# A change to a kernel

A Trainium2 kernel in raw Bass. Each change is traced through the code before it is run; then its result is given, and at the end why.

## The inputs

From the reference program:

~~~python
D_MODEL = 1024
BATCH = 1
SEQ = 128
DEPTH = 2
DEC_BATCH = 1
DEC_SEQ = 256
PAST_LEN = 128
GRID_W = 64
N_MIXERS = 2
N_ATTN_LAYERS = (DEPTH + 1) // 2
N_FOURIER_LAYERS = DEPTH // 2
N_HEADS = 8
HEAD_DIM = 64
V_DIM = 2 * HEAD_DIM
Q_WIDTH = N_HEADS * 2 * HEAD_DIM
K_WIDTH = N_HEADS * 2 * HEAD_DIM
V_WIDTH = N_HEADS * V_DIM
QKV_WIDTH = Q_WIDTH + K_WIDTH + V_WIDTH
ROPE_BASE = 10000.0
Q_BLOCK = 128
N_FOURIER_GROUPS = 8
FOURIER_GROUP_DIM = D_MODEL // N_FOURIER_GROUPS
N_EXPERT_GROUPS = 4
EXPERTS_PER_GROUP = 8
N_EXPERTS = N_EXPERT_GROUPS * EXPERTS_PER_GROUP
D_EXPERT = 256
TOP_K_IN_GROUP = 2
N_MOD = 6
LN_EPS = 1e-5
DEEPNORM_ALPHA = (2.0 * DEPTH) ** 0.25
DEEPNORM_BETA = (8.0 * DEPTH) ** -0.25
kernel_name = "hybrid_diffattn_fnet_hmoe_diffusion_step"
_drawn_inputs = setup_inputs
def setup_inputs(seed: int = 0) -> dict:
    key = jax.random.key(seed)
    ks = jax.random.split(key, 24)
    f32 = jnp.float32
    d = D_MODEL
    def nrm(k, shape, scale):
        return jax.random.normal(k, shape, f32) * scale
    return {
        "x_prompt": nrm(ks[0], (BATCH, SEQ, d), 1.0),
        "x_sample": nrm(ks[1], (DEC_BATCH, DEC_SEQ, d), 1.0),
        "cache_k": nrm(ks[2], (DEC_BATCH, N_ATTN_LAYERS, PAST_LEN, N_HEADS, 2 * HEAD_DIM), 1.0),
        "cache_v": nrm(ks[3], (DEC_BATCH, N_ATTN_LAYERS, PAST_LEN, N_HEADS, V_DIM), 1.0),
        "c": nrm(ks[4], (DEC_BATCH, d), 1.0),
        "c_ctx": nrm(ks[5], (d,), 1.0),
        "w_ada": nrm(ks[6], (DEPTH, d, N_MOD * d), d ** -0.5),
        "b_ada": nrm(ks[7], (DEPTH, N_MOD * d), 0.02),
        "ln_gain": 1.0 + nrm(ks[8], (DEPTH, 2, d), 0.02),
        "ln_bias": nrm(ks[9], (DEPTH, 2, d), 0.02),
        "w_qkv": nrm(ks[10], (N_ATTN_LAYERS, d, QKV_WIDTH), d ** -0.5),
        "w_attn_out": nrm(ks[11], (N_ATTN_LAYERS, V_WIDTH, d), V_WIDTH ** -0.5 * DEEPNORM_BETA),
        "lambda_q1": nrm(ks[12], (N_ATTN_LAYERS, HEAD_DIM), 0.1),
        "lambda_k1": nrm(ks[13], (N_ATTN_LAYERS, HEAD_DIM), 0.1),
        "lambda_q2": nrm(ks[14], (N_ATTN_LAYERS, HEAD_DIM), 0.1),
        "lambda_k2": nrm(ks[15], (N_ATTN_LAYERS, HEAD_DIM), 0.1),
        "subln_gain": 1.0 + nrm(ks[16], (N_ATTN_LAYERS, V_DIM), 0.02),
        "w_fourier_out": nrm(ks[17], (N_FOURIER_LAYERS, d, d), d ** -0.5 * DEEPNORM_BETA),
        "w_router_group": nrm(ks[18], (DEPTH, d, N_EXPERT_GROUPS), d ** -0.5),
        "w_router_expert": nrm(ks[19], (DEPTH, d, N_EXPERTS), d ** -0.5),
        "w_expert_gate": nrm(ks[20], (DEPTH, N_EXPERTS, d, D_EXPERT), d ** -0.5),
        "w_expert_up": nrm(ks[21], (DEPTH, N_EXPERTS, d, D_EXPERT), d ** -0.5),
        "w_expert_down": nrm(ks[22], (DEPTH, N_EXPERTS, D_EXPERT, d), D_EXPERT ** -0.5 * DEEPNORM_BETA),
    }
def setup_inputs(seed=0):
    import zlib
    import numpy as np
    out = dict(_drawn_inputs(seed))
    spreads = {}
    factors = {'lambda_q1': 3.578, 'lambda_q2': 8.0, 'lambda_k2': 3.019, 'subln_gain': 5.857}
    for name, (base, spread) in spreads.items():
        noise = np.random.default_rng([zlib.crc32(name.encode()), seed]).standard_normal(out[name].shape)
        drawn = base * np.exp(spread * noise) if base else spread * noise
        out[name] = __import__('jax').numpy.asarray(drawn.astype(out[name].dtype))
    for name, factor in factors.items():
        out[name] = (out[name] * factor).astype(out[name].dtype)
    return out
~~~

## The kernel

This version passes the check below. Parts that the changes do not touch are left out, as marked.

~~~python
import math
from contextlib import ExitStack
import numpy as np
import concourse.bass as bass
from concourse import mybir
F32 = mybir.dt.float32
I32 = mybir.dt.int32
U32 = mybir.dt.uint32
ALU = mybir.AluOpType
ACT = mybir.ActivationFunctionType
AX = mybir.AxisListType.X
P = 128
D = 1024
KC = D // P
TILES = 3
TOK = TILES * P
HEADS = 8
HD = 64
NMOD = 6
GROUPS, PER_GROUP = 4, 8
EXPERTS = GROUPS * PER_GROUP
FE = 256
CAP = 64
PAIRS = EXPERTS // 2
PASSES = TOK // CAP
NLOG = GROUPS + EXPERTS
SLOTS = 4
SLOT = 6 * D
EPS = 1e-5
ALPHA = (2.0 * 2) ** 0.25
LAM_INIT = 0.8 - 0.6 * math.exp(0.0)
SCALE = HD ** -0.5
INVALID = 4096
ADA_UNITS = NMOD * D // 512
# ... lines 35 to 47 stand in the diff
DMAS = {"ada": 1, "qkv": 3, "out": 1, "expert": 2}
# ... lines 49 to 101 left out
class Memory:
    def __init__(self, nc, ctx):
# ... lines 104 to 108 left out
        self.hT = sb("hT", [P, KC, TOK])
# ... lines 110 to 112 left out
        self.wr = sb("wr", [P, 2, KC, NLOG])
        self.cond = sb("cond", [2 * KC, P])
        self.silu = sb("silu", [P, KC, 32])
        self.col = sb("col", [P, 2, 2, 4, 2])
        self.lams = sb("lams", [P, 8])
        self.gain8 = sb("gain8", [P, P])
        self.stats = sb("stats", [P, TILES, 2, 6])
        self.mv = sb("mv", [P, TILES, 2])
        self.rstd = sb("rstd", [P, TILES])
# ... lines 122 to 128 left out
        self.rs_v = sb("rs_v", [P, TILES])
        self.rs_t = sb("rs_t", [P, TILES])
# ... lines 131 to 143 left out
        self.qkv = [view(9 * b, TILES * QK_W).rearrange("p (t n) -> p t n", t=TILES) for b in range(2)]
# ... lines 145 to 162 left out
        self.L = small(TILES, NLOG)
# ... lines 164 to 175 left out
        self.tmp = view(0, TILES * D).rearrange("p (t n) -> p t n", t=TILES)
        self.U = view(0, TILES * KC * 2 * P).rearrange("p (t g n) -> p t g n", t=TILES, g=KC)
        self.dft = view(24, NDFT)
        self.gates = view(30, 2 * D).rearrange("p (i n) -> p i n", i=2)
        self.gb = view(38, 2 * D).rearrange("p (i n) -> p i n", i=2)
# ... lines 181 to 185 left out
        self.O = [view(22 + 4 * b, D) for b in range(2)]
        self.Y = view(0, TILES * 2 * D).rearrange("p (t k n) -> p t k n", t=TILES, k=2)
        self.psum = ctx.enter_context(nc.psum_tensor("psum", [P, 8 * 512], F32))
        self.bank = [self.psum[:, 512 * b:512 * b + 512] for b in range(8)]
        self.fT = self.h[:, :, :].rearrange("p t n -> p (t n)").rearrange("p (k n) -> p k n", k=KC)
    def const(self, name):
        return self.rows[:, _C[name][0]:_C[name][1]]
    def unit(self, n):
        return self.ring[:, n % SLOTS, :]
def bc(ap, shape):
    return ap.to_broadcast(shape)
def build(nc, A):
    ctx = ExitStack()
    with ctx:
        mem = Memory(nc, ctx)
        bank = mem.bank
# ... lines 202 to 209 left out
        cond_in, rows_in, router_in, x_in, lam_in, ctx_in, ints_in = (
# ... lines 211 to 215 left out
        ada_ps, ada_done = sem("ada_ps"), sem("ada_done")
        col_ps, col_done = sem("col_ps"), sem("col_done")
        norm_ready = sem("norm_ready")
        t8_ps, t8_act, t8_dve = sem("t8_ps"), sem("t8_act"), sem("t8_dve")
# ... lines 220 to 225 left out
        gate_ps, gate_sb = sem("gate_ps"), sem("gate_sb")
        proj_ps, proj_used = sem("proj_ps"), sem("proj_used")
        gb_in, gb_used = sem("gb_in"), sem("gb_used")
        rows_ps = sem("rows_ps")
        turn_ps, turn_lo, turn_hi = sem("turn_ps"), sem("turn_lo"), sem("turn_hi")
        y_scaled = sem("y_scaled")
        logits_ps, route_in, route_out, pos_ps, msum_done = (
            sem(n) for n in ("logits_ps", "route_in", "route_out", "pos_ps", "msum_done"))
# ... lines 234 to 236 left out
        four_ps, four_act, four_dve = sem("four_ps"), sem("four_act"), sem("four_dve")
# ... lines 238 to 241 left out
        dve_chain, act_chain, pool_chain = sem("dve_chain"), sem("act_chain"), sem("pool_chain")
# ... lines 243 to 246 left out
        main = [moe_sems(f"main{l}") for l in range(2)]
        extra = moe_sems("extra")
        def passes(eng, l, S, first, body, start=None):
            eng.wait_ge(words_done, l + 1)
            with eng.Fori(0, 2) as half:
                word = eng.value_load(mem.words[0:1, bass.ds(half, 1)], min_val=0, max_val=(1 << 24) - 1)
                with eng.Fori(0, PAIRS // 4) as it:
                    for b in range(2):
# ... lines 255 to 257 left out
                        with eng.If(times > 0):
                            with eng.Fori(0, times) as r:
                                body(n, b, r + 1, eng.snap(further[eng]))
                                eng.reg_add(further[eng], further[eng], 1)
                        if start is not None:
# ... lines 263 to 270 stand in the diff
        def wait_used(eng, n):
            kind, l, u = UNITS[n]
            if kind == "ada":
                eng.wait_ge(ada_ps, ADA_ORDER.index(n) + 1)
# ... lines 275 to 283 stand in the diff
                    eng.wait_ge(y_in[t], 16 * (l + 1))
        def wait_turn(eng, use, t):
            eng.wait_ge(turn_lo, TILES * use + t + 1)
            eng.wait_ge(turn_hi, TILES * use + t + 1)
        def wait_t8(eng, use):
            eng.wait_ge(t8_act, 4 * (use + 1))
            eng.wait_ge(t8_dve, 4 * (use + 1))
# ... lines 291 to 359 left out
        def _(pool):
            chain = [0]
            def link(ins):
                chain[0] += 1
                ins.then_inc(pool_chain, 1)
                pool.wait_ge(pool_chain, chain[0])
# ... lines 366 to 414 left out
            for l in range(2):
# ... lines 416 to 426 left out
                def first(n, b, it):
# ... lines 428 to 437 left out
        def _(pe):
# ... lines 439 to 446 stand in the diff
                    for j in range(4):
                        last = pe.matmul(out[32 * j:32 * j + 32, 0:P], mem.silu[:, k, :],
                                         w[:, k, P * j:P * j + P], start=(k == 0), stop=(k == KC - 1))
                last.then_inc(ada_ps, 1)
                count["ada"] += 1
# ... lines 452 to 455 left out
            def t8(src):
                for k in range(KC):
                    for t in range(TILES):
                        last = pe.transpose(bank[k][:, P * t:P * t + P], src[:, t, P * k:P * k + P], ident)
                    last.then_inc(t8_ps, 1)
            def turn(t, banks):
                for c in range(KC):
                    last = pe.transpose(bank[banks[c // 4]][:, P * (c % 4):P * (c % 4) + P],
                                        mem.h[:, t, P * c:P * c + P], ident)
                    if c % 4 == 3:
                        last.then_inc(turn_ps, 1)
            def spread(l, vec, i, banks):
                for half in range(2):
                    for j in range(4):
                        last = pe.matmul(banks[half][:, P * j:P * j + P],
# ... lines 471 to 502 stand in the diff
                for k in range(KC):
                    last = pe.matmul(bank[i % 2][:, 0:384], mem.hT[:, k, P * t:P * t + P],
# ... lines 505 to 520 left out
            def scores(g):
# ... lines 522 to 526 left out
                lo, hi = (0, P) if t == 0 else (P, TOK + P)
# ... lines 528 to 538 left out
            def pv(g):
# ... lines 540 to 547 left out
                for c, rhs in enumerate(v):
# ... lines 549 to 558 stand in the diff
                        head_transposes(g // 3)
                    if u < 4:
                        qkv_group(u, s)
                    if u >= 1:
# ... lines 563 to 576 stand in the diff
            def gt(S, n):
# ... lines 578 to 583 left out
                last.then_inc(S["gt_ps"], 1)
# ... lines 585 to 616 left out
            def mlp(l):
                S, base = main[l], MOE_BASE[l]
                def first(n, b, it):
# ... lines 620 to 634 left out
                    down(extra, k, b, slots, [])
# ... lines 636 to 671 stand in the diff
                        last = pe.matmul(bank[1][:, EXPERTS * t:EXPERTS * t + EXPERTS],
                                         mem.const("tri" if s == t else "ones"), mem.Msum[:, s, :],
                                         start=(s == 0), stop=(s == t))
                for s in range(TILES):
                    last = pe.matmul(bank[1][:, EXPERTS * TILES:EXPERTS * (TILES + 1)], mem.const("ones"),
                                     mem.Msum[:, s, :], start=(s == 0), stop=(s == TILES - 1))
# ... lines 678 to 695 stand in the diff
                        pe.wait_ge(chan_act if n % 2 == 0 else chan_dve, (n - 4) // 2 + 1)
                    for i in range(2):
                        last = pe.matmul(bank[(0, 1, 3, 4)[n % 4]][:, 256 * i:256 * i + 256],
# ... lines 699 to 706 stand in the diff
            over_channels(0)
# ... lines 708 to 714 left out
            for g in range(KC):
                out = bank[5 + g % 2]
                if g >= 2:
                    pe.wait_ge(four_act if g % 2 == 0 else four_dve, (g - 2) // 2 + 1)
# ... lines 719 to 724 left out
                last.then_inc(four_ps, 1)
# ... lines 726 to 754 stand in the diff
                nc.scalar.copy(mem.gates[:, i, :], mem.psum[:, 512 * banks:512 * banks + D]).then_inc(gate_sb, 1)
            def load_norm(idx):
                if idx >= 1:
                    act.wait_ge(gb_used, idx)
                for i, name in enumerate(("ln_gain", "ln_bias")):
                    act.dma_start(mem.gb[:, i, :], A[name][idx // 2, idx % 2].partition_broadcast(P)).then_inc(gb_in, 16)
            for i, src in enumerate((A["c_ctx"].rearrange("(k p) -> k p", p=P),
                                     A["c"].rearrange("b (k p) -> (b k) p", p=P))):
                act.dma_start(mem.cond[KC * i:KC * i + KC, :], src).then_inc(cond_in, 16)
# ... lines 764 to 775 left out
            act.dma_start(mem.ctxk, A["cache_k"][0, 0].rearrange("s h d -> s (h d)")).then_inc(ctx_in, 16)
            act.dma_start(mem.ctxv, A["cache_v"][0, 0].rearrange("s h d -> s (h d)")).then_inc(ctx_in, 16)
            for l in range(2):
                act.dma_start(mem.wr[:, l, :, 0:GROUPS], A["w_router_group"][l].rearrange("(p k) n -> p k n", p=P)
                              ).then_inc(router_in, 16)
# ... lines 781 to 787 stand in the diff
                for s in range(6):
                    g = 6 * (u - 1) + s
                    if u >= 1 and s % 3 == 0:
                        act.wait_ge(qkT_ps, g // 3 + 1)
                        nc.scalar.copy(mem.qT, bank[3][:, 0:TOK]).then_inc(qT_sb, 1)
                    if u >= 1:
                        w = P if g % 3 == 0 else TOK
                        act.wait_ge(nb_done, g + 1)
                        for j in range(2):
                            nc.scalar.activation(mem.p[g % 2][j][:, 0:w], bank[5 + j][:, 0:w], ACT.Exp,
                                                 bias=mem.nb[:, g % 2, j:j + 1], scale=SCALE,
# ... lines 799 to 805 stand in the diff
                            act.wait_ge(kv_stored[u % 2], 32)
                        nc.scalar.copy(mem.qkv[u % 2][:, t, 384 * half:384 * half + 384],
                                       bank[i % 2][:, 0:384]).then_inc(qkv_sb, 1)
            t8_evict(T8_O)
            def gt_evict(S, n, b):
                act.wait_ge(S["gt_ps"], n + 1)
# ... lines 812 to 816 left out
            def o_evict(S, n, b):
                act.wait_ge(S["d_ps"], n + 1)
                act.wait_ge(S["o_free"], n + 1)
                nc.scalar.copy(mem.O[b][:, 0:512], bank[5]).then_inc(S["o_act"], 1)
# ... lines 821 to 823 left out
            def expert_input(l):
                for t in range(TILES):
# ... lines 826 to 838 stand in the diff
                              t_dram[l].rearrange("(r p n) o -> p r (n o)", r=PASSES, p=P)).then_inc(table_in, 16)
            def mlp(l):
                S = main[l]
                act.sem_inc(S["o_act"], 1)
                def first(n, b, it):
# ... lines 844 to 859 left out
                for t in range(TILES):
                    act.wait_ge(y_in[t], 16 * (l + 1))
                    nc.scalar.activation(mem.Y[:, t, 0, :], mem.Y[:, t, 0, :], ACT.Copy,
# ... lines 863 to 878 stand in the diff
            for g in range(0, KC, 2):
                act.wait_ge(four_ps, g + 1)
# ... lines 881 to 887 stand in the diff
                act.wait_ge(x_done, t + 1)
# ... lines 889 to 892 left out
        def _(dve):
# ... lines 894 to 896 left out
            def mark(ins):
                chain[0] += 1
                ins.then_inc(dve_chain, 1)
# ... lines 900 to 907 stand in the diff
                    link(V.tensor_tensor(t, y, y, ALU.mult))
                    link(V.scalar_tensor_tensor(out=t, in0=t, scalar=-0.5, in1=v, op0=ALU.mult, op1=ALU.mult))
                    link(V.scalar_tensor_tensor(out=y, in0=t, scalar=1.5, in1=y, op0=ALU.add, op1=ALU.mult))
            def tile_stats(t):
# ... lines 912 to 931 stand in the diff
                                       scalar=1.0 if u // 2 in (1, 4) else 0.0, in1=src,
                                       op0=ALU.add, op1=ALU.add).then_inc(ada_done, 1)
            def columns(l):
# ... lines 935 to 951 stand in the diff
            finish_stats(last)
            normalised()
            dve.wait_ge(bias_in, 16 * 2)
            for u in range(4):
# ... lines 956 to 962 stand in the diff
                                       scale=1.0, scalar=0.0, op0=ALU.mult, op1=ALU.add,
# ... lines 964 to 990 left out
            def head_norm(g):
# ... lines 992 to 999 left out
                if t == TILES - 1:
                    link(V.tensor_scalar(mem.rs_v[:, :], mem.ss[:, :], EPS, None, ALU.add))
                    inverse_sqrt(mem.rs_y[:, :])
                    for i in range(TILES):
                        oi = mem.h[:, i, P * head:P * head + P]
# ... lines 1005 to 1011 stand in the diff
# ... lines 1012 to 1015 left out
                    if g >= 1:
# ... lines 1017 to 1024 stand in the diff
            head_norm(STEPS - 1)
            t8_evict(T8_O)
            def post_norm(idx, last):
                finish_stats(last)
                dve.wait_ge(gb_in, 32 * (idx + 1))
                scaled, out = [None] * TILES, [None] * TILES
                def scale(t):
                    scaled[t] = mark(V.scalar_tensor_tensor(out=mem.x[:, t, :], in0=mem.x[:, t, :],
                                                            scalar=mem.mv[:, t, 0:1], in1=mem.gb[:, 0, :],
                                                            op0=ALU.subtract, op1=ALU.mult))
                def shift(t):
                    dve.wait_ge(dve_chain, scaled[t])
                    ins = V.scalar_tensor_tensor(out=mem.x[:, t, :], in0=mem.x[:, t, :],
                                                 scalar=mem.rstd[:, t:t + 1], in1=mem.gb[:, 1, :],
                                                 op0=ALU.mult, op1=ALU.add)
                    if idx == 3:
                        ins.then_inc(x_done, 1)
                    elif t == TILES - 1:
                        ins.then_inc(gb_used, 1)
                    else:
                        out[t] = mark(ins)
                scale(0)
                scale(1)
                shift(0)
                scale(2)
                shift(1)
                if idx == 3:
                    shift(2)
                    return None
                dve.wait_ge(dve_chain, out[0])
                tile_stats(0)
                shift(2)
                dve.wait_ge(dve_chain, out[1])
# ... lines 1058 to 1077 stand in the diff
                link(V.tensor_tensor(tmp, eq, bc(w, shape), ALU.mult))
                link(V.tensor_reduce(top, tmp, AX, ALU.max))
# ... lines 1080 to 1090 left out
            def route(l):
# ... lines 1092 to 1098 stand in the diff
                V.tensor_tensor(r12[0], lg, bc(r3[:, 0].unsqueeze(2), s4), ALU.subtract).then_inc(route_in, 1)
# ... lines 1100 to 1148 left out
                link(V.tensor_reduce(mem.further, mem.r80, AX, ALU.add))
# ... lines 1150 to 1179 stand in the diff
                              ).then_inc(S["gt_dve"], 1)
            def up_times(S, n, b):
                dve.wait_ge(S["sil"], n + 1)
                V.tensor_tensor(mem.act[b], mem.sil[b], bank[b][:, FE:2 * FE], ALU.mult).then_inc(S["act"], 1)
# ... lines 1184 to 1196 left out
            def mlp(l):
                S = main[l]
                dve.sem_inc(S["o_dve"], 1)
                def first(n, b, it):
# ... lines 1201 to 1221 left out
            def combine(l):
# ... lines 1223 to 1248 left out
                gate(2)
# ... lines 1250 to 1287 stand in the diff
        "w_attn_out", "lambda_q1", "lambda_k1", "lambda_q2", "lambda_k2", "subln_gain", "w_fourier_out",
# ... lines 1289 to 1304 left out
~~~

## The check

Each version is built for the chip and then run in the instruction-level simulator with its race detector on. The run must end, and the outputs must be finite and agree with the reference within bounds. A version can fail by a data race, a semaphore race, a deadlock, NaN or inf, wrong values, a read of memory that it has not written, or a refusal by the build. The simulator fills memory that was never written with NaN and refuses most reads of bytes that still belong to an earlier tile. The race detector takes semaphore waits and drains, with what follows from them, as order. Queue order serves between TensorE's matmuls and transposes, except in the row-tile case below; on another engine it does not order a compute instruction's write after an earlier compute instruction's read, whatever the distance. It also counts as data races, when nothing orders them, two engines on one PSUM bank and 32-partition quadrant, reads included; two matmuls from different row tiles of one tiling mode into one bank and quadrant; and two Pool instructions in which different Q7 cores both read or both write the same 16 partitions, the cores being counted from each operand's start partition. A wait on an engine's compute instruction covers its earlier compute instructions. Most reads of SBUF or PSUM bytes last written under another tensor's name are refused, padding included.

## Change 1, to the kernel above

~~~diff
--- before.py
+++ after.py
@@ -35,13 +35,14 @@
 QK_W = 768
 STEPS = 3 * HEADS
 UNITS = [("ada", 0, u) for u in range(4)]
-_rest = [("ada", 0, u) for u in range(4, ADA_UNITS)] + [("ada", 1, u) for u in range(4)]
+_rest = [("ada", 0, u) for u in range(4, ADA_UNITS)] + [("ada", 1, u) for u in range(ADA_UNITS - 2)]
+BETWEEN = [_rest[3 * _u:3 * _u + 3] for _u in range(4)] + [_rest[12:]]
 for _u in range(4):
-    UNITS += [("qkv", 0, _u)] + _rest[3 * _u:3 * _u + 3]
-UNITS += [("out", 0, 0), ("out", 0, 1)]
+    UNITS += [("qkv", 0, _u)] + BETWEEN[_u]
+UNITS += BETWEEN[4] + [("out", 0, 0), ("out", 0, 1)]
 MOE_BASE = [len(UNITS)]
 UNITS += [("expert", 0, e) for e in range(EXPERTS)]
-UNITS += [("ada", 1, u) for u in range(4, ADA_UNITS)] + [("out", 1, 0), ("out", 1, 1)]
+UNITS += [("ada", 1, u) for u in range(ADA_UNITS - 2, ADA_UNITS)] + [("out", 1, 0), ("out", 1, 1)]
 MOE_BASE.append(len(UNITS))
 UNITS += [("expert", 1, e) for e in range(EXPERTS)]
 AT = {unit: n for n, unit in enumerate(UNITS)}
@@ -263,8 +264,10 @@
                             start(n, b)
         further = {}
         block = ctx.enter_context(nc.Block())
-        T8_LN, T8_O = 0, 1
-        TURN_ROUTE, TURN_LN = [0, 2], 1
+        T8_O = 0
+        TURN_ROUTE, TURN_LN = [1, 3], [0, 2]
+        FIRST_TILES = (1, 2, 0)
+        FIRST_BANKS = ((0, 1), (2, 5), (6, 7))
         def wait_unit(eng, n):
             eng.wait_ge(landed[n % SLOTS], LANDED[n])
         ADA_ORDER = [n for n, unit in enumerate(UNITS) if unit[0] == "ada"]
@@ -275,9 +278,7 @@
             elif kind == "qkv":
                 eng.wait_ge(qkv_ps, 6 * u + 6)
             elif kind == "out":
-                eng.wait_ge(proj_ps, 6 * l + 3 * u + 3)
-            elif u // 2 < PAIRS - 1:
-                eng.wait_ge(main[l]["gt_ps"], u // 2 + 3)
+                eng.wait_ge(proj_ps, 6 * l + 5 + u)
             else:
                 eng.wait_ge(mlp_end, l + 1)
                 for t in range(TILES):
@@ -439,8 +440,8 @@
             count = {"ada": 0}
             def ada(n, to):
                 wait_unit(pe, n)
-                if count["ada"] >= SLOTS:
-                    pe.wait_ge(ada_done, count["ada"])
+                if count["ada"] >= 2:
+                    pe.wait_ge(ada_done, count["ada"] - (1 if to != 3 else 0))
                 w = mem.unit(n)[:, 0:KC * 512].rearrange("p (k n) -> p k n", k=KC)
                 out = bank[to]
                 for k in range(KC):
@@ -471,32 +472,36 @@
                                          mem.const("sel")[:, P * (2 * j + i):P * (2 * j + i) + P],
                                          mem.m[:, l, 2 * vec + half, :], start=True, stop=True)
                 return last
-            def project(l, srcT, half):
-                n = AT["out", l, half]
-                wait_unit(pe, n)
-                w = mem.unit(n)[:, 0:KC * 512].rearrange("p (k n) -> p k n", k=KC)
-                for t in range(TILES):
+            def project(l, srcT, t, banks):
+                for half in range(2):
+                    n = AT["out", l, half]
+                    wait_unit(pe, n)
+                    w = mem.unit(n)[:, 0:KC * 512].rearrange("p (k n) -> p k n", k=KC)
                     for k in range(KC):
-                        last = pe.matmul(bank[3 * half + t], srcT[:, k, P * t:P * t + P], w[:, k, :],
+                        last = pe.matmul(bank[banks[half]], srcT[:, k, P * t:P * t + P], w[:, k, :],
                                          start=(k == 0), stop=(k == KC - 1))
                     last.then_inc(proj_ps, 1)
             pe.wait_ge(cond_in, 32)
             pe.wait_ge(rows_in, 16)
             pe.transpose(bank[0][:, 0:2 * KC], mem.cond[:, :], mem.const("ident")[0:2 * KC, 0:2 * KC]).then_inc(cond_ps, 1)
             pe.wait_ge(silu_done, 2)
-            for u in range(4):
+            for u in range(2):
                 ada(AT["ada", 0, u], 3 + u)
+            for j, t in enumerate(FIRST_TILES):
+                pe.wait_ge(norm_ready, t + 1)
+                turn(t, FIRST_BANKS[j])
+            for u in range(2, 4):
+                ada(AT["ada", 0, u], 3 + u % 2)
             pe.wait_ge(ada_done, 4)
             columns(0)
-            pe.wait_ge(norm_ready, 3)
-            pe.wait_ge(col_done, 1)
-            t8(mem.h)
             def qkv_group(u, g):
                 n = AT["qkv", 0, u]
                 i = 6 * u + g
-                t, half = (1, 2, 0)[g // 2], g % 2
+                t, half = FIRST_TILES[g // 2], g % 2
                 if g == 0:
                     wait_unit(pe, n)
+                if u == 0:
+                    wait_turn(pe, TURN_LN[0], g // 2)
                 if i >= 2:
                     pe.wait_ge(qkv_sb, i - 1)
                 w = mem.unit(n).rearrange("p (k n) -> p k n", k=KC)
@@ -549,10 +554,10 @@
                     last = pe.matmul(out, mem.pdT[g % 2][:, P * c:P * c + P], rhs, start=(c == 0),
                                      stop=(c == len(v) - 1))
                 last.then_inc(pv_ps, 1)
-            wait_t8(pe, T8_LN)
-            pe.wait_ge(ctx_in, 32)
             for u in range(5):
-                between = [AT["qkv", 0, u] + 1 + i for i in range(3)] if u < 4 else []
+                between = [AT[unit] for unit in BETWEEN[u]]
+                if u == 1:
+                    pe.wait_ge(ctx_in, 32)
                 for s in range(6):
                     g = 6 * (u - 1) + s
                     if u >= 1 and s % 3 == 0:
@@ -563,14 +568,16 @@
                         scores(g)
                     if g >= 1:
                         pd_transposes(g - 1)
-                    if s % 2 == 1 and between:
+                    if s % 2 == 1 and u < 4:
                         ada(between[s // 2], 3)
+                    if u == 4:
+                        ada(between[s], 3)
                     if g >= 1:
                         pv(g - 1)
             pd_transposes(STEPS - 1)
             pv(STEPS - 1)
             pe.wait_ge(o_done, STEPS)
-            pe.wait_ge(ada_done, 16)
+            pe.wait_ge(ada_done, 22)
             t8(mem.h)
             further[pe] = pe.alloc_register("further")
             pe.reg_mov(further[pe], 0)
@@ -636,36 +643,39 @@
                 gt(S, 0)
                 passes(pe, l, S, first, body)
                 pe.drain().then_inc(mlp_end, 1)
-            def mixer_output(l, srcT):
+            def router(l, t):
+                for k in range(KC):
+                    last = pe.matmul(bank[2][:, NLOG * t:NLOG * t + NLOG], mem.hT[:, k, P * t:P * t + P],
+                                     mem.wr[:, l, k, :], start=(k == 0), stop=(k == KC - 1))
+                return last
+            def mixer_to_experts(l, srcT):
                 spread(l, 2, 0, (bank[6], bank[7])).then_inc(gate_ps, 1)
-                project(l, srcT, 0)
-                pe.wait_ge(gate_sb, 4 * l + 1)
-                spread(l, 2, 1, (bank[6], bank[7])).then_inc(gate_ps, 1)
-                project(l, srcT, 1)
-            def expert_input(l):
+                spread(l, 2, 1, (bank[4], bank[5])).then_inc(gate_ps, 1)
+                project(l, srcT, 0, (0, 1))
+                pe.wait_ge(gate_sb, 4 * l + 2)
+                spread(l, 4, 0, (bank[4], bank[5]))
+                spread(l, 3, 0, (bank[6], bank[7])).then_inc(rows_ps, 1)
+                project(l, srcT, 1, (2, 3))
+                pe.wait_ge(norm_ready, 6 * l + 4)
+                spread(l, 4, 1, (bank[4], bank[5]))
+                spread(l, 3, 1, (bank[6], bank[7])).then_inc(rows_ps, 1)
+                turn(0, (0, 1))
+                pe.wait_ge(proj_used, 6 * l + 4)
+                project(l, srcT, 2, (2, 3))
+                pe.wait_ge(norm_ready, 6 * l + 5)
+                wait_turn(pe, TURN_ROUTE[l], 0)
+                turn(1, (0, 1))
+                pe.wait_ge(router_in, 64)
                 pe.wait_ge(proj_used, 6 * (l + 1))
-                pe.wait_ge(gate_sb, 4 * l + 2)
-                for i in range(2):
-                    spread(l, 4, i, (bank[4 * i], bank[4 * i + 1]))
-                    spread(l, 3, i, (bank[4 * i + 2], bank[4 * i + 3])).then_inc(rows_ps, 1)
-                def router(t):
-                    wait_turn(pe, TURN_ROUTE[l], t)
-                    for k in range(KC):
-                        last = pe.matmul(bank[0][:, NLOG * t:NLOG * t + NLOG], mem.hT[:, k, P * t:P * t + P],
-                                         mem.wr[:, l, k, :], start=(k == 0), stop=(k == KC - 1))
-                    return last
-                pe.wait_ge(norm_ready, 6 * l + 4)
-                turn(0, (0, 1))
-                pe.wait_ge(norm_ready, 6 * l + 5)
-                turn(1, (2, 3))
-                pe.wait_ge(router_in, 64)
-                router(0)
+                router(l, 0)
+                wait_turn(pe, TURN_ROUTE[l], 1)
+                router(l, 1)
                 pe.wait_ge(norm_ready, 6 * l + 6)
-                turn(2, (4, 5))
-                router(1)
-                router(2).then_inc(logits_ps, 1)
+                turn(2, (0, 1))
                 spread(l, 5, 0, (bank[6], bank[7])).then_inc(gate_ps, 1)
-                spread(l, 5, 1, (bank[2], bank[3])).then_inc(gate_ps, 1)
+                wait_turn(pe, TURN_ROUTE[l], 2)
+                router(l, 2).then_inc(logits_ps, 1)
+                spread(l, 5, 1, (bank[4], bank[5])).then_inc(gate_ps, 1)
                 pe.wait_ge(msum_done, l + 1)
                 for t in range(TILES):
                     for s in range(t + 1):
@@ -678,18 +688,17 @@
                 last.then_inc(pos_ps, 1)
                 pe.wait_ge(gate_sb, 4 * l + 4)
             wait_t8(pe, T8_O)
-            mixer_output(0, mem.hT)
-            expert_input(0)
+            mixer_to_experts(0, mem.hT)
             mlp(0)
             columns(1)
             pe.wait_ge(col_done, 2)
             def turn_tile(t):
                 pe.wait_ge(norm_ready, 7 + t)
                 if t >= 1:
-                    wait_turn(pe, TURN_LN, t - 1)
+                    wait_turn(pe, TURN_LN[1], t - 1)
                 turn(t, (5, 6))
             def over_channels(t):
-                wait_turn(pe, TURN_LN, t)
+                wait_turn(pe, TURN_LN[1], t)
                 for gp in range(4):
                     n = 4 * t + gp
                     if n >= 4:
@@ -699,8 +708,8 @@
                                          mem.hT[:, 2 * gp + i, P * t:P * t + P], mem.dft[:, 0:256],
                                          start=True, stop=True)
                     last.then_inc(chan_ps, 1)
-                    if n < 8:
-                        ada(AT["ada", 1, 4 + n], 7)
+            for i in range(2):
+                ada(AT["ada", 1, ADA_UNITS - 2 + i], (2, 7)[i])
             turn_tile(0)
             turn_tile(1)
             pe.wait_ge(dft_in, 16)
@@ -726,29 +735,22 @@
             pe.wait_ge(four_act, KC // 2)
             pe.wait_ge(four_dve, KC // 2)
             pe.wait_ge(ada_done, 2 * ADA_UNITS)
-            mixer_output(1, mem.fT)
-            expert_input(1)
+            mixer_to_experts(1, mem.fT)
             mlp(1)
         @block.scalar
         def _(act):
-            def t8_evict(use, l=None):
+            def t8_evict(use):
                 for k in range(0, KC, 2):
                     act.wait_ge(t8_ps, KC * use + k + 1)
-                    if l is None:
-                        last = nc.scalar.copy(mem.hT[:, k, :], bank[k][:, 0:TOK])
-                    else:
-                        for i, (lo, hi) in enumerate(((0, P), (P, TOK))):
-                            last = nc.scalar.activation(mem.hT[:, k, lo:hi], bank[k][:, lo:hi], ACT.Identity,
-                                                        bias=mem.col[:, 0, k // 4, k % 4, i:i + 1],
-                                                        scale=mem.col[:, 1, k // 4, k % 4, i:i + 1])
-                    last.then_inc(t8_act, 1)
-            def turn_evict(t, part):
-                act.wait_ge(turn_ps, 2 * (TILES * TURN_LN + t) + part + 1)
+                    nc.scalar.copy(mem.hT[:, k, :], bank[k][:, 0:TOK]).then_inc(t8_act, 1)
+            def turn_evict(l, j):
+                t = FIRST_TILES[j] if l == 0 else j
                 i = 0 if t == 0 else 1
-                for j in range(4):
-                    last = nc.scalar.activation(mem.hT[:, 4 * part + j, P * t:P * t + P],
-                                                bank[5 + part][:, P * j:P * j + P], ACT.Identity,
-                                                bias=mem.col[:, 0, part, j, i:i + 1], scale=mem.col[:, 1, part, j, i:i + 1])
+                src = bank[FIRST_BANKS[j][0] if l == 0 else 5]
+                act.wait_ge(turn_ps, 2 * (TILES * TURN_LN[l] + j) + 1)
+                for c in range(4):
+                    last = nc.scalar.activation(mem.hT[:, c, P * t:P * t + P], src[:, P * c:P * c + P], ACT.Identity,
+                                                bias=mem.col[:, 0, 0, c, i:i + 1], scale=mem.col[:, 1, 0, c, i:i + 1])
                 last.then_inc(turn_lo, 1)
             def gate_evict(n, i, banks):
                 act.wait_ge(gate_ps, n)
@@ -781,7 +783,8 @@
                 act.dma_start(mem.wr[:, l, :, GROUPS:], A["w_router_expert"][l].rearrange("(p k) n -> p k n", p=P)
                               ).then_inc(router_in, 16)
             act.wait_ge(col_done, 1)
-            t8_evict(T8_LN, 0)
+            for j in range(TILES):
+                turn_evict(0, j)
             act.wait_ge(lam_prod, 2)
             nc.scalar.activation(mem.lams[:, 2:4], mem.lams[:, 0:2], ACT.Exp).then_inc(lam_done, 1)
             for u in range(5):
@@ -799,7 +802,7 @@
                                                  accum_out=mem.ssum[:, g % 2, j:j + 1]).then_inc(exp_done, 1)
                     if u < 4:
                         i = 6 * u + s
-                        t, half = (1, 2, 0)[s // 2], s % 2
+                        t, half = FIRST_TILES[s // 2], s % 2
                         act.wait_ge(qkv_ps, i + 1)
                         if s == 0 and u >= 2:
                             act.wait_ge(pv_ps, 6 * (u - 1))
@@ -826,13 +829,13 @@
                     for part, done in enumerate((turn_lo, turn_hi)):
                         act.wait_ge(turn_ps, 2 * (TILES * TURN_ROUTE[l] + t) + part + 1)
                         nc.scalar.copy(mem.hT[:, 4 * part:4 * part + 4, P * t:P * t + P],
-                                       bank[2 * t + part].rearrange("p (c s) -> p c s", c=4)).then_inc(done, 1)
+                                       bank[part].rearrange("p (c s) -> p c s", c=4)).then_inc(done, 1)
                 act.wait_ge(route_in, 2 * l + 1)
                 nc.scalar.activation(mem.r12[1], mem.r12[0], ACT.Exp).then_inc(route_out, 1)
                 act.wait_ge(route_in, 2 * l + 2)
                 nc.scalar.activation(mem.r3[:, 6], mem.r3[:, 5], ACT.Exp).then_inc(route_out, 1)
                 for i in range(2):
-                    gate_evict(4 * l + 3 + i, i, (6, 2)[i])
+                    gate_evict(4 * l + 3 + i, i, (6, 4)[i])
                 load_norm(2 * l + 1)
                 act.wait_ge(ids_out, 96 * (l + 1))
                 act.dma_start(mem.table[:, 0:PASSES * PAIRS].rearrange("p (r n) -> p r n", r=PASSES),
@@ -863,16 +866,16 @@
                                          scale=mem.w[:, 0, t:t + 1]).then_inc(y_scaled, 1)
             load_norm(0)
             gate_evict(1, 0, 6)
-            gate_evict(2, 1, 6)
+            gate_evict(2, 1, 4)
             expert_input(0)
             mlp(0)
             act.wait_ge(col_done, 2)
-            turn_evict(0, 0)
             turn_evict(1, 0)
+            turn_evict(1, 1)
             for n in range(0, 4 * TILES, 2):
                 t, gp = n // 4, n % 4
                 if n == 4:
-                    turn_evict(2, 0)
+                    turn_evict(1, 2)
                 act.wait_ge(chan_ps, n + 1)
                 nc.scalar.copy(mem.U[:, t, 2 * gp:2 * gp + 2, :],
                                bank[(0, 1, 3, 4)[n % 4]].rearrange("p (g n) -> p g n", g=2)).then_inc(chan_act, 1)
@@ -881,7 +884,7 @@
                 nc.scalar.copy(mem.fT[:, g, :], bank[5 + g % 2][:, 0:TOK]).then_inc(four_act, 1)
             load_norm(2)
             gate_evict(5, 0, 6)
-            gate_evict(6, 1, 6)
+            gate_evict(6, 1, 4)
             expert_input(1)
             mlp(1)
             for t in range(TILES):
@@ -900,8 +903,8 @@
                 return chain[0]
             def link(ins):
                 dve.wait_ge(dve_chain, mark(ins))
-            def inverse_sqrt(y):
-                v, t = mem.rs_v[:, :], mem.rs_t[:, :]
+            def inverse_sqrt(y, tiles=slice(0, TILES)):
+                v, t = mem.rs_v[:, tiles], mem.rs_t[:, tiles]
                 link(V.tensor_scalar(t.bitcast(I32), v.bitcast(I32), 1, None, ALU.logical_shift_right))
                 link(V.tensor_scalar(y.bitcast(I32), t.bitcast(I32), -1.0, float(0x5F3759DF), ALU.mult, ALU.add))
                 for _ in range(3):
@@ -912,20 +915,22 @@
                 for i in range(2):
                     last = V.bn_stats(mem.stats[:, t, i, :], mem.x[:, t, 512 * i:512 * i + 512])
                 return last
-            def finish_stats(last):
+            def finish_stats(last, tiles=range(TILES)):
+                part = slice(tiles[0], tiles[-1] + 1)
                 link(last)
-                for t in range(TILES):
+                for t in tiles:
                     last = V.bn_aggr(mem.mv[:, t, :], mem.stats[:, t, :, :].rearrange("p i n -> p (i n)"))
                 link(last)
-                link(V.tensor_scalar(mem.rs_v[:, :], mem.mv[:, :, 1], EPS, None, ALU.add))
-                inverse_sqrt(mem.rstd[:, :])
+                link(V.tensor_scalar(mem.rs_v[:, part], mem.mv[:, part, 1], EPS, None, ALU.add))
+                inverse_sqrt(mem.rstd[:, part], part)
             def normalised():
                 for t in range(TILES):
                     V.tensor_scalar(mem.h[:, t, :], mem.x[:, t, :], mem.mv[:, t, 0:1], mem.rstd[:, t:t + 1],
                                     ALU.subtract, ALU.mult).then_inc(norm_ready, 1)
             def ada_add(n):
                 l, u = UNITS[n][1:]
-                src = bank[7 if l == 1 and u >= 4 else 3 + u if l == 0 and u < 4 else 3][:, 0:P]
+                first, last = l == 0 and u < 4, l == 1 and u >= ADA_UNITS - 2
+                src = bank[3 + u % 2 if first else (2, 7)[u % 2] if last else 3][:, 0:P]
                 ada_count[0] += 1
                 dve.wait_ge(ada_ps, ada_count[0])
                 V.scalar_tensor_tensor(out=mem.m[:, l, u, :], in0=mem.m[:, l, u, :],
@@ -935,17 +940,20 @@
                 dve.wait_ge(col_ps, l + 1)
                 V.tensor_copy(mem.col[:, :, :, :, :].rearrange("p s u j i -> p (s u j) i"),
                               bank[3].rearrange("p (c r) -> p c r", r=32)[:, :, 0:2]).then_inc(col_done, 1)
-            def t8_evict(use, l=None):
+            def t8_evict(use):
                 for k in range(1, KC, 2):
                     dve.wait_ge(t8_ps, KC * use + k + 1)
-                    if l is None:
-                        last = V.tensor_copy(mem.hT[:, k, :], bank[k][:, 0:TOK])
-                    else:
-                        for i, (lo, hi) in enumerate(((0, P), (P, TOK))):
-                            last = V.tensor_scalar(mem.hT[:, k, lo:hi], bank[k][:, lo:hi],
-                                                   mem.col[:, 1, k // 4, k % 4, i:i + 1],
-                                                   mem.col[:, 0, k // 4, k % 4, i:i + 1], ALU.mult, ALU.add)
-                    last.then_inc(t8_dve, 1)
+                    V.tensor_copy(mem.hT[:, k, :], bank[k][:, 0:TOK]).then_inc(t8_dve, 1)
+            def turn_evict(l, j):
+                t = FIRST_TILES[j] if l == 0 else j
+                i = 0 if t == 0 else 1
+                src = bank[FIRST_BANKS[j][1] if l == 0 else 6]
+                dve.wait_ge(turn_ps, 2 * (TILES * TURN_LN[l] + j) + 2)
+                for c in range(4):
+                    last = V.tensor_scalar(mem.hT[:, 4 + c, P * t:P * t + P], src[:, P * c:P * c + P],
+                                           mem.col[:, 1, 1, c, i:i + 1], mem.col[:, 0, 1, c, i:i + 1],
+                                           ALU.mult, ALU.add)
+                last.then_inc(turn_hi, 1)
             dve.wait_ge(x_in, 48)
             for t in range(TILES):
                 last = tile_stats(t)
@@ -956,7 +964,8 @@
                 ada_add(AT["ada", 0, u])
             columns(0)
             dve.wait_ge(col_done, 1)
-            t8_evict(T8_LN, 0)
+            for j in range(TILES):
+                turn_evict(0, j)
             dve.wait_ge(lam_in, 16 * 5)
             for i in range(2):
                 V.tensor_tensor_reduce(out=mem.lamtmp, in0=mem.lam[:, 2 * i, :], in1=mem.lam[:, 2 * i + 1, :],
@@ -1005,7 +1014,7 @@
                         V.scalar_tensor_tensor(out=oi, in0=oi, scalar=mem.rs_y[:, i:i + 1], in1=mem.gain8[:, :],
                                                op0=ALU.mult, op1=ALU.mult).then_inc(o_done, 1)
             for u in range(5):
-                between = [AT["qkv", 0, u] + 1 + i for i in range(3)] if u < 4 else []
+                between = [AT[unit] for unit in BETWEEN[u]]
                 for s in range(6):
                     g = 6 * (u - 1) + s
                     if u >= 1:
@@ -1017,8 +1026,10 @@
                         pdT_evict(g - 1)
                     if u >= 1:
                         difference(g)
-                    if s % 2 == 1 and between:
+                    if s % 2 == 1 and u < 4:
                         ada_add(between[s // 2])
+                    if u == 4:
+                        ada_add(between[s])
                     if g >= 1:
                         head_norm(g - 1)
             pdT_evict(STEPS - 1)
@@ -1058,20 +1069,43 @@
                 tile_stats(1)
                 dve.wait_ge(gb_used, idx + 1)
                 return tile_stats(2)
-            def mixer_output(l):
-                for half in range(2):
-                    for t in range(TILES):
-                        i = 0 if t == 0 else 1
-                        part = slice(512 * half, 512 * half + 512)
-                        dve.wait_ge(gate_sb, 4 * l + 1 + i)
-                        dve.wait_ge(proj_ps, 6 * l + 3 * half + t + 1)
-                        V.tensor_tensor(mem.tmp[:, t, part], bank[3 * half + t], mem.gates[:, i, part], ALU.mult
-                                        ).then_inc(proj_used, 1)
-                        dve.wait_ge(proj_used, 6 * l + 3 * half + t + 1)
-                        link(V.scalar_tensor_tensor(out=mem.x[:, t, part], in0=mem.x[:, t, part], scalar=ALPHA,
-                                                    in1=mem.tmp[:, t, part], op0=ALU.mult, op1=ALU.add))
-                        last = V.bn_stats(mem.stats[:, t, half, :], mem.x[:, t, part])
-                return post_norm(2 * l, last)
+            def mixer_to_experts(l):
+                for t in range(TILES):
+                    i = 0 if t == 0 else 1
+                    x, tmp = mem.x[:, t, :], mem.tmp[:, t, :]
+                    mean, rstd = mem.mv[:, t, 0:1], mem.rstd[:, t:t + 1]
+                    dve.wait_ge(gate_sb, 4 * l + 1 + i)
+                    for half in range(2):
+                        n, part = 6 * l + 2 * t + half + 1, slice(512 * half, 512 * half + 512)
+                        dve.wait_ge(proj_ps, n)
+                        V.tensor_tensor(tmp[:, part], bank[(2 if t == 1 or t == 2 else 0) + half],
+                                        mem.gates[:, i, part], ALU.mult).then_inc(proj_used, 1)
+                        dve.wait_ge(proj_used, n)
+                        link(V.scalar_tensor_tensor(out=x[:, part], in0=x[:, part], scalar=ALPHA,
+                                                    in1=tmp[:, part], op0=ALU.mult, op1=ALU.add))
+                        last = V.bn_stats(mem.stats[:, t, half, :], x[:, part])
+                    finish_stats(last, [t])
+                    if t == 0:
+                        dve.wait_ge(gb_in, 32 * (2 * l + 1))
+                    link(V.scalar_tensor_tensor(out=x, in0=x, scalar=mean, in1=mem.gb[:, 0, :],
+                                                op0=ALU.subtract, op1=ALU.mult))
+                    shifted = V.scalar_tensor_tensor(out=x, in0=x, scalar=rstd, in1=mem.gb[:, 1, :],
+                                                     op0=ALU.mult, op1=ALU.add)
+                    if t < TILES - 1:
+                        link(shifted)
+                    else:
+                        shifted.then_inc(gb_used, 1)
+                        dve.wait_ge(gb_used, 2 * l + 1)
+                    finish_stats(tile_stats(t), [t])
+                    dve.wait_ge(rows_ps, 2 * l + 1 + i)
+                    link(V.scalar_tensor_tensor(out=tmp, in0=x, scalar=mean, in1=mem.psum[:, 2048:2048 + D],
+                                                op0=ALU.subtract, op1=ALU.mult))
+                    V.scalar_tensor_tensor(
+                        out=mem.h[:, t, :].rearrange("p (c k) -> p k c", c=KC),
+                        in0=tmp.rearrange("p (k c) -> p k c", c=KC), scalar=rstd,
+                        in1=mem.psum[:, 2048 + D:2048 + 2 * D].rearrange("p (k c) -> p k c", c=KC),
+                        op0=ALU.mult, op1=ALU.add).then_inc(norm_ready, 1)
+                route(l)
             def first_true(dst, tmp, eq, n, top):
                 shape = [P, TILES, n]
                 w = mem.const("descend")[:, 8 - n:8].unsqueeze(1)
@@ -1092,7 +1126,7 @@
                 r3, r12, r24 = mem.r3, mem.r12, mem.r24
                 s4, s8, s32 = [P, TILES, GROUPS], [P, TILES, PER_GROUP], [P, TILES, GROUPS, PER_GROUP]
                 dve.wait_ge(logits_ps, l + 1)
-                link(V.tensor_copy(mem.L.rearrange("p t n -> p (t n)"), bank[0][:, 0:TILES * NLOG]))
+                link(V.tensor_copy(mem.L.rearrange("p t n -> p (t n)"), bank[2][:, 0:TILES * NLOG]))
                 lg = mem.L[:, :, 0:GROUPS]
                 le = mem.L[:, :, GROUPS:].rearrange("p t (g e) -> p t g e", g=GROUPS)
                 link(V.tensor_reduce(r3[:, 0], lg, AX, ALU.max))
@@ -1150,30 +1184,6 @@
                 link(V.tensor_tensor(mem.further, mem.further, mem.const("octal"), ALU.mult))
                 link(V.tensor_reduce(mem.words_f[:, :], mem.further.rearrange("p (h n) -> p h n", h=2), AX, ALU.add))
                 V.tensor_copy(mem.words[:, :], mem.words_f[:, :]).then_inc(words_done, 1)
-            def expert_input(l, last):
-                finish_stats(last)
-                scaled = [None] * TILES
-                def scale(t):
-                    i = 0 if t == 0 else 1
-                    dve.wait_ge(rows_ps, 2 * l + 1 + i)
-                    scaled[t] = mark(V.scalar_tensor_tensor(
-                        out=mem.tmp[:, t, :], in0=mem.x[:, t, :], scalar=mem.mv[:, t, 0:1],
-                        in1=mem.psum[:, 2048 * i:2048 * i + D], op0=ALU.subtract, op1=ALU.mult))
-                def shift(t):
-                    i = 0 if t == 0 else 1
-                    dve.wait_ge(dve_chain, scaled[t])
-                    V.scalar_tensor_tensor(
-                        out=mem.h[:, t, :].rearrange("p (c k) -> p k c", c=KC),
-                        in0=mem.tmp[:, t, :].rearrange("p (k c) -> p k c", c=KC), scalar=mem.rstd[:, t:t + 1],
-                        in1=mem.psum[:, 2048 * i + D:2048 * i + 2 * D].rearrange("p (k c) -> p k c", c=KC),
-                        op0=ALU.mult, op1=ALU.add).then_inc(norm_ready, 1)
-                scale(0)
-                scale(1)
-                shift(0)
-                scale(2)
-                shift(1)
-                shift(2)
-                route(l)
             def gt_evict(S, n, b):
                 dve.wait_ge(S["gt_ps"], n + 1)
                 V.tensor_copy(mem.GT[b][:, 4:8, :], bank[3].rearrange("p (c s) -> p c s", c=4)
@@ -1250,38 +1260,29 @@
                 sums(1)
                 onto(2)
                 return post_norm(2 * l + 1, sums(2))
-            def turn_evict(t, part):
-                dve.wait_ge(turn_ps, 2 * (TILES * TURN_LN + t) + part + 1)
-                i = 0 if t == 0 else 1
-                for j in range(4):
-                    last = V.tensor_scalar(mem.hT[:, 4 * part + j, P * t:P * t + P], bank[5 + part][:, P * j:P * j + P],
-                                           mem.col[:, 1, part, j, i:i + 1], mem.col[:, 0, part, j, i:i + 1],
-                                           ALU.mult, ALU.add)
-                last.then_inc(turn_hi, 1)
             for b in range(2):
                 dve.wait_ge(kv_stored[b], 64)
-            expert_input(0, mixer_output(0))
+            mixer_to_experts(0)
             mlp(0)
             columns(1)
             finish_stats(combine(0))
             normalised()
             dve.wait_ge(col_done, 2)
-            turn_evict(0, 1)
+            for i in range(2):
+                ada_add(AT["ada", 1, ADA_UNITS - 2 + i])
+            turn_evict(1, 0)
             turn_evict(1, 1)
             for n in range(1, 4 * TILES, 2):
                 t, gp = n // 4, n % 4
                 if n == 5:
-                    turn_evict(2, 1)
+                    turn_evict(1, 2)
                 dve.wait_ge(chan_ps, n + 1)
                 V.tensor_copy(mem.U[:, t, 2 * gp:2 * gp + 2, :],
                               bank[(0, 1, 3, 4)[n % 4]].rearrange("p (g n) -> p g n", g=2)).then_inc(chan_dve, 1)
-                for i in range(n - 1, n + 1):
-                    if i < 8:
-                        ada_add(AT["ada", 1, 4 + i])
             for g in range(1, KC, 2):
                 dve.wait_ge(four_ps, g + 1)
                 V.tensor_copy(mem.fT[:, g, :], bank[5 + g % 2][:, 0:TOK]).then_inc(four_dve, 1)
-            expert_input(1, mixer_output(1))
+            mixer_to_experts(1)
             mlp(1)
             combine(1)
 _INS = ["x_prompt", "x_sample", "cache_k", "cache_v", "c", "c_ctx", "w_ada", "b_ada", "ln_gain", "ln_bias", "w_qkv",
~~~

### Trace

1. Hunks in order.
 - UNITS: ada layer 1 units 0 to 9 move ahead of the attention output. BETWEEN has groups of 3, 3, 3, 3 and 6. MOE_BASE[0] moves.
 - Uses: T8_O becomes 0, TURN_ROUTE [1, 3], TURN_LN [0, 2]; FIRST_TILES and FIRST_BANKS are new.
 - wait_used: the "out" count changes and the early expert release on `gt_ps` goes.
 - PE `ada` wait: now from count 2.
 - PE `project`: one tile, both halves, chosen banks.
 - PE start: turns replace t8; `ada` in banks 3 and 4; qkv_group waits for turns.
 - PE attention: six more adas in bank 3 at u = 4; `ada_done` 22.
 - PE `mixer_to_experts`: projection, row spreads, turns and router are interleaved; logits in bank 2.
 - PE layer 1: last two adas in banks 2 and 7.
 - ACT: turn_evict, banks 0/1 for the route turns, gates from banks 4 and 6.
 - DVE: per-tile finish_stats, ada_add banks, turn_evict, `mixer_to_experts`; expert_input removed.

2. Unit counts. `_rest` holds 8 + 10 = 18 units, so BETWEEN[4] has 18 - 12 = 6, one per s at u = 4 on both PE and DVE. MOE_BASE[0] = 4 + 4 + 18 + 2 = 28 and MOE_BASE[1] = 28 + 32 + 2 + 2 = 64. Adas before `t8(mem.h)` are 4 + 18 = 22, the new wait. The total is 24 = 2 * ADA_UNITS. The counts agree.

3. wait_used. With the tile-wise project, `proj_ps` goes 1, 2 for tile 0, 3, 4 for tile 1, and 5, 6 for tile 2. Half 0 is last read at 5 and half 1 at 6, so `6 * l + 5 + u` is right. Could expert loads hang, as every expert unit now waits for `mlp_end`? The four units after the experts (ada 10, ada 11, out 0, out 1) follow experts 28 to 31 in the ring, and for them a later wait is harmless. Whether the loader also calls wait_used for experts 0 to 27 stands in omitted lines. If it did, expert 4 would wait for the end of its own MLP. This stays open.

4. First turns. Adas 0 and 1 use banks 3 and 4. Ada 2 (bank 3, count 2) waits for `ada_done` 2, and ada 3 (bank 4, count 3) waits for 2, which covers ada 1. Turns write banks 0/1, 2/5 and 6/7. Bank 0 held the cond transpose, and PE has waited for `silu_done` 2. DVE issues normalised() before its ada_adds, so `norm_ready` does not depend on them. ACT waits for `turn_ps` 2j + 1 and DVE for 2j + 2, matching the increments at c = 3 and c = 7. qkv_group(0, 0) writes bank 0 after wait_turn for j = 0, which covers the readers of banks 0 and 1. By g = 4 all three turns are drained, so banks 2, 5, 6 and 7 are free for u = 1. Both evictions follow `col_done`, so bank 3 is free for the next ada too.

5. Attention at u = 4. Each ada comes after scores(g), which needs qT, and waits for all earlier `ada_done`. The DVE order is the same. At s = 3 head_transposes follows the ada of s = 2 in bank 3; its wait is in omitted lines. The earlier loop already had an ada at s = 5 followed at once by head_transposes at s = 0, but the form of that wait is not visible. No failure is shown here.

6. Layer 0 mixer, banks. After wait_t8 all banks are drained. Gates go to 6/7 and 4/5, projection of tile 0 to 0/1. `gate_sb` 2 precedes the row spreads into 4 to 7. DVE reads floats 2048 to 4095, which are banks 4 to 7, after `rows_ps` 1 for tile 0 and 2 for tiles 1 and 2. Spread i = 1 waits for `norm_ready` 4, after the tile 0 reads. project(2) reuses banks 2/3 after `proj_used` 4, the two tile 1 reads included. Router writes bank 2 after `proj_used` 6. Turn 0 reuses 0/1 after `norm_ready` 4, and turns 1 and 2 reuse them after wait_turn. These close.

7. Layer 0 mixer, source. srcT is `mem.hT`, and project(t) reads columns P*t to P*t + P. ACT rewrites the columns of tile 0 only after turn(0), issued after project(0) and project(1); project(2) reads the columns of tile 2, rewritten only after turn(2). Each tile's columns are read before they are replaced. DVE writes `mem.h`, a different buffer from hT, whose t8 reads finished before wait_t8. Closed.

8. Layer 1 mixer, source. The call is `mixer_to_experts(1, mem.fT)`, and `self.fT = self.h[:, :, :].rearrange("p t n -> p (t n)").rearrange("p (k n) -> p k n", k=KC)`. So fT is the storage of `mem.h`: 3072 floats per partition, 384 per k. Does DVE write `mem.h` while fT is still needed? For t = 0 DVE ends with a write of `mem.h[:, 0, :]`, floats 0 to 1023. Those are fT k = 0 (0 to 383), k = 1 (384 to 767) and part of k = 2 (768 to 1151). project(1) reads `srcT[:, k, 128:256]`: floats 128 to 255, 512 to 639 and 896 to 1023 for k = 0, 1, 2, all inside that write.

9. Is there an order between them? With l = 1 DVE has waited for `gate_sb` 5, `proj_ps` 7 and 8, `gb_in` 96 and `rows_ps` 3. On PE the increment to `rows_ps` 3 is on `spread(l, 3, 0, ...)`, issued before `project(l, srcT, 1, (2, 3))`. project(1) reports only through `proj_ps` 9 and 10, which DVE waits for in its t = 1 trip, after the tile 0 write. In the other direction, PE's wait for `norm_ready` 10 is after project(1). So neither access is ordered against the other: PE reads and a DVE write of the same SBUF bytes. PE queue order covers PE's own instructions only; the Trainium skill's architecture overview says engines run in parallel and synchronise only through semaphores.

10. project(2) is worse in data: it is issued after `norm_ready` 10, so it reads columns 256 to 383 of k = 0 and 1 after tile 0 of h has replaced them. The same holds between DVE's tile 1 write (floats 1024 to 2047) and project(2): DVE waits for `rows_ps` 4 and `proj_ps` 10, while project(2) raises 11 and 12. The removed schedule issued all six projections first, and its expert_input came after them all had been consumed.

11. Remaining places. The last adas: count 22 with bank 2 waits for `ada_done` 21, though 22 was waited for earlier; count 23 with bank 7 waits for 22. DVE's ada_add picks (2, 7)[u % 2] for u = 10 and 11, which agrees. In layer 1 turn values 2*(3*2 + j) + 1 and + 2 and TURN_ROUTE 3 follow in order. DVE's `gb_used` counts 1 and 3 fit post_norm's 2.

12. Weighing. The loader's omitted use of wait_used leaves a possible earlier hang, but no printed line shows it. The fT/h overlap is certain on every schedule in layer 1: unordered for project(1), and ordered the wrong way for tile 0 against project(2). The race detector would meet the unordered pair before any output is compared. The forecast is a data race on `mem.h`.

Verdict before the run: it fails with a data race (chance of passing: 3 in 100).

### Result

The version failed with a data race.

~~~text
RaceCondition: Single-core race (core 0)
WRITE(h) without proper synchronization with prior op READ(h) which is PE instruction #2479, but this WRITE is only synchronized with PE instructions through #2470.
Prior Instruction I-3266 :  PE Matmult wait:S[slot_landed3]>=384 out=[dt.float32@psum_set+1536:[[4096, 128], [1, 512]]] in=[dt.float32@ring_set+18432:[[24576, 128], [1, 512]], dt.float32@h_set+128:[[3072, 128], [1, 128]]] start_tensor_calc=True stop_tensor_calc=False tile_size=(128, 128) tile_position=(0, 0) 
Current Instruction I-5829 : DVE TensorScalarPtr wait:S[dve_chain]>=421 out=[dt.float32@h_set:[[3072, 128], [1, 128], [128, 8]]] in=[dt.float32@arena_set:[[12800, 128], [1, 1024]], dt.float32@rstd_set:[[3, 128], [1, 1]], dt.float32@psum_set+3072:[[4096, 128], [1, 1024]]] op0=AluOpType.mult reverse0=False op1=AluOpType.add reverse1=False apply_transpose=False is_tensor_scalar_addr=False is_scalar_tensor_tensor=True is_tensor_tensor_scan=False negate_second_output=False  update:S[norm_ready]++1
~~~

## Trying a fix

Step 9 found it: I-5829 is DVE's tile 0 write of `h` (update `norm_ready`), and PE #2479 at `h_set+128`, bank 3, is project(1)'s half 1, `k` 0. Moving `fT` onto `hT` also cures step 10's stale reads; delaying DVE would undo the interleaving.

~~~diff
--- before.py
+++ after.py
@@ -189,5 +189,5 @@
         self.psum = ctx.enter_context(nc.psum_tensor("psum", [P, 8 * 512], F32))
         self.bank = [self.psum[:, 512 * b:512 * b + 512] for b in range(8)]
-        self.fT = self.h[:, :, :].rearrange("p t n -> p (t n)").rearrange("p (k n) -> p k n", k=KC)
+        self.fT = self.hT
     def const(self, name):
         return self.rows[:, _C[name][0]:_C[name][1]]
~~~

`hT` has the same shape, and needs no space. Its channel reads precede the `four_ps` increments on PE, likely all of them given the left-out lines, so the `fT` evictions follow them. Route evictions replace each tile's columns only after its projection, as in layer 0, while DVE writes `h` alone. The risk is a left-out reader of `hT` or a later fault that the stop in layer 1 hid; passing looks likely. Chance of passing: 88 in 100.

The patched version passed the check.

The run confirms that with `fT` on `hT` the message is gone and nothing behind it stops the check; the patched version was not run on a chip. The patch cures the fault: projections and the writes of `h` no longer share bytes, and the patch adds no wait. The forecast's claim about all channel reads rested in part on left-out lines, as it said; the pass fits it.

## Why change 1 failed

The deciding rule, from the Trainium skill's architecture overview, is that engines synchronise only through semaphores; the message shows that DVE's write was ordered only after PE instructions through #2470, and the read is #2479. In the earlier kernel all six projections were consumed before `expert_input` wrote `mem.h`, and that protected the alias.

A chip would be harmed by the failing version: `project` for tile 2 is issued after `norm_ready` 10 and reads replaced floats on every schedule. This was not run on a chip.

The trace in hindsight. The forecast was right; steps 8 and 9 decided it. Step 1 is loose: it says that layer 1 ada units 0 to 9 move ahead of the attention output, but the old `_rest` already held units 0 to 3 there, so only units 4 to 9 move; the counts in step 2 are unaffected. Step 3's open doubt, whether the loader makes early experts wait for `mlp_end`, rested on omitted lines; the patched version keeps those lines and its run ended, so no hang comes from them. Step 5 left the head transposes' wait on bank 3 open for the same reason; those lines are also unchanged in the patched version, whose pass settles it for the checker. In step 10, "The same holds" is loose: DVE's tile 1 write and `project` for tile 2 are unordered, as the waits named there show, while only the tile 0 write is ordered ahead of those reads.

To carry over. When a schedule of "all tiles of stage one, then stage two" becomes tile by tile, look up every alias of the buffer stage two writes. If the alias is regrouped along another axis, one tile's write can cover bytes that later tiles have still to read.
